# A change to a kernel

A Trainium2 kernel in Tile for eight cores. Each change is traced through the code before it is run; then its result is given, and at the end why.

## The inputs

From the reference program:

~~~python
D_MODEL = 1024
BATCH = 1
SEQ = 256
DEPTH = 1
MIX_WIDTH = D_MODEL
MOBA_HEAD_DIM = 64
MOBA_WIDTH = MIX_WIDTH // 2
MOBA_HEADS = MOBA_WIDTH // MOBA_HEAD_DIM
MOBA_BLOCK = 256
MOBA_TOPK = 3
MOBA_Q_CHUNK = 64
GDN_HEAD_DIM = 128
GDN_WIDTH = MIX_WIDTH - MOBA_WIDTH
GDN_HEADS = GDN_WIDTH // GDN_HEAD_DIM
GDN_CONV = 4
GDN_CHUNK = 64
N_GROUPS = 4
EXPERTS_PER_GROUP = 8
EXPERT_TOPK = 2
EXPERT_FF = D_MODEL // 4
RMS_EPS = 1e-6
IN_SPLITS = (MOBA_WIDTH, MOBA_WIDTH, MOBA_WIDTH, 3 * GDN_WIDTH, GDN_WIDTH, GDN_HEADS, GDN_HEADS)
IN_PROJ_WIDTH = 3 * MOBA_WIDTH + 4 * GDN_WIDTH + 2 * GDN_HEADS
kernel_name = 'hybrid_moba_gdn_hmoe'
_drawn_inputs = setup_float32
def setup_float32(seed: int = 0) -> dict:
    key = jax.random.key(0)
    ks = jax.random.split(key, 16)
    f32 = jnp.float32
    D = D_MODEL
    x = jax.random.normal(ks[0], (BATCH, SEQ, D), f32)
    attn_norm = 1.0 + 0.02 * jax.random.normal(ks[1], (DEPTH, D), f32)
    w_in = jax.random.normal(ks[2], (DEPTH, D, IN_PROJ_WIDTH), f32) * D ** -0.5
    conv_w = jax.random.normal(ks[3], (DEPTH, GDN_CONV, 3 * GDN_WIDTH), f32) * GDN_CONV ** -0.5
    A_log = jnp.log(jax.random.uniform(ks[4], (DEPTH, GDN_HEADS), f32, 1.0, 16.0))
    dt = jnp.exp(jax.random.uniform(ks[5], (DEPTH, GDN_HEADS), f32, np.log(1e-3), np.log(1e-1)))
    dt_bias = dt + jnp.log(-jnp.expm1(-dt))
    gdn_norm = 1.0 + 0.02 * jax.random.normal(ks[6], (DEPTH, GDN_HEAD_DIM), f32)
    w_out = jax.random.normal(ks[7], (DEPTH, MIX_WIDTH, D), f32) * MIX_WIDTH ** -0.5
    ffn_norm = 1.0 + 0.02 * jax.random.normal(ks[8], (DEPTH, D), f32)
    w_group = jax.random.normal(ks[9], (DEPTH, D, N_GROUPS), f32) * D ** -0.5
    w_router = jax.random.normal(ks[10], (DEPTH, D, N_GROUPS * EXPERTS_PER_GROUP), f32) * D ** -0.5
    w_gate = jax.random.normal(ks[11], (DEPTH, N_GROUPS, EXPERTS_PER_GROUP, D, EXPERT_FF), f32) * D ** -0.5
    w_up = jax.random.normal(ks[12], (DEPTH, N_GROUPS, EXPERTS_PER_GROUP, D, EXPERT_FF), f32) * D ** -0.5
    w_down = jax.random.normal(ks[13], (DEPTH, N_GROUPS, EXPERTS_PER_GROUP, EXPERT_FF, D), f32) * EXPERT_FF ** -0.5
    final_norm = 1.0 + 0.02 * jax.random.normal(ks[14], (D,), f32)
    return {'x': x, 'attn_norm': attn_norm, 'w_in': w_in, 'conv_w': conv_w, 'A_log': A_log,
            'dt_bias': dt_bias, 'gdn_norm': gdn_norm, 'w_out': w_out, 'ffn_norm': ffn_norm,
            'w_group': w_group, 'w_router': w_router, 'w_gate': w_gate, 'w_up': w_up,
            'w_down': w_down, 'final_norm': final_norm}
def setup_float32(seed=0):
    import zlib
    import numpy as np
    out = dict(_drawn_inputs(seed))
    spreads = {}
    factors = {'gdn_norm': 3.486, 'final_norm': 8.219, 'ffn_norm': 3.303}
    for name, (base, spread) in spreads.items():
        noise = np.random.default_rng([zlib.crc32(name.encode()), seed]).standard_normal(out[name].shape)
        drawn = base * np.exp(spread * noise) if base else spread * noise
        out[name] = __import__('jax').numpy.asarray(drawn.astype(out[name].dtype))
    for name, factor in factors.items():
        out[name] = (out[name] * factor).astype(out[name].dtype)
    return out
def setup_inputs():
    return {k: jnp.asarray(v).astype(jnp.bfloat16) for k, v in setup_float32(0).items()}
~~~

## The kernel

This version passes the check below. Parts that the changes do not touch are left out, as marked.

~~~python
import contextlib
import ml_dtypes
import numpy as np
import concourse.bass as bass
from concourse import mybir
F32 = mybir.dt.float32
BF = mybir.dt.bfloat16
FH = mybir.dt.float16
OP = mybir.AluOpType
AF = mybir.ActivationFunctionType
AX = mybir.AxisListType
ET = mybir.EngineType
GROUP = [list(range(8))]
NEG = -1.0e30
CAP = 32
EPS = 1e-6
OFF = 512.0
def input_shard_spec():
    return {
        "w_gate": (None, ("core_a", "core_b"), "hbm", None, None),
        "w_up": (None, ("core_a", "core_b"), "hbm", None, None),
        "w_down": (None, ("core_a", "core_b"), "hbm", None, None),
    }
def _const_tables():
    r = np.arange(128)
    p, f = r[:, None], r[None, :]
    cols = {}
    cols["m8"] = ((p // 8 == f // 8) & (p < f)).astype(np.float32)
    cols["m8T"] = cols["m8"].T
    cols["m32T"] = ((p // 32 == f // 32) & (p // 8 > f // 8)).astype(np.float32)
    cols["m128T"] = (p // 32 > f // 32).astype(np.float32)
    cols["causal"] = np.where(f > p, NEG, 0.0)
    cols["upper_s"] = (p < f) + OFF * (p == f)
    cols["iota"] = np.broadcast_to(np.arange(CAP, dtype=np.float32)[None, :], (128, CAP))
    cols["tok4"] = (p % 32 == f % 32).astype(np.float32)
    for tt in range(2):
        cols[f"sel{tt}"] = (p % 16 + 16 * tt == r[None, :32]).astype(np.float32)
    off, at, parts = {}, 0, []
    for k, v in cols.items():
        off[k] = (at, v.shape[1])
        at += v.shape[1]
        parts.append(v)
    return np.ascontiguousarray(np.concatenate(parts, 1).astype(ml_dtypes.bfloat16)), off
def kernel(tc, ins, outs):
    nc = tc.nc
    out = outs[0]
    v, s, g, t = nc.vector, nc.scalar, nc.gpsimd, nc.tensor
    carr, coff = _const_tables()
    ctab = nc.inline_tensor(carr)
    def mm(o, l, r, start=True, stop=True, tp=None):
        t.matmul(o, lhsT=l, rhs=r, start=start, stop=stop, tile_position=tp)
    with tc.sbuf_pool(name="sb", bufs=1) as sb, contextlib.ExitStack() as es:
        def T(name, shape, dt=F32):
            return sb.tile(shape, dt, name=name)
        id_ = T("id_", [128, 128], BF)
        id16 = T("id16", [128, 128], FH)
        g16 = T("g16", [128, 128], FH)
        ident = id_[:]
        x_nat = T("x_nat", [128, 2, 1024], BF)
        ct = T("ct", list(carr.shape), BF)
        vec = T("vec", [16, 128], BF)
        w_k = T("w_k", [128, 8, 128], BF)
        w_q = T("w_q", [128, 8, 128], BF)
        w_v = T("w_v", [128, 8, 128], BF)
        w_n = T("w_n", [128, 8, 128], BF)
        w_ab = T("w_ab", [128, 8, 2, 4], BF)
        w_a2 = T("w_a2", [128, 8, 2, 1], BF)
        w_m = T("w_m", [128, 8, 128], BF)
        adr = T("adr", [128, 2, 4], BF)
        gnr = T("gnr", [128, 64], BF)
        wrg = T("wrg", [128, 8, 4], BF)
        wrr = T("wrr", [128, 8, 32], BF)
        wrs = T("wrs", [128, 36], BF)
        fnp = T("fnp", [128, 8], BF)
        w_row = T("w_row", [128, 1024], BF)
        w_o = T("w_o", [128, 8, 128], BF)
        x_sl = T("x_sl", [128, 2, 128], BF)
        wgu = T("wgu", [128, 4, 8, 512], BF)
        wd = T("wd", [128, 4, 2, 1024], BF)
        fin = T("fin", [128, 256], BF)
        xv = ins["x"][0].rearrange("(t p) d -> t p d", p=128)
        w_in = ins["w_in"][0].rearrange("(k p) c -> p k c", p=128)
        wov = ins["w_out"][0].rearrange("(a r p) c -> a p r c", a=2, p=64)
        fnv = ins["final_norm"].rearrange("(q c) -> q c", q=4)
        def wload(eng, dst, off, n):
            eng.dma_start(out=dst, in_=w_in[:, :, bass.ds(off, n)])
        cvs = T("cvs", [4, 1536], BF)
        ones = T("ones", [128, 128], BF)
        ones32 = T("ones32", [128, 128])
        nhalf = T("nhalf", [128, 2])
        phalf = T("phalf", [128, 2])
        idz = T("idz", [128, 256])
        id32 = idz[:, 0:128]
        raws = {nm: T("raw_" + nm, [128, 260], FH) for nm in ("gk", "gq", "gv")}
        with tc.manual_schedule(engines={ET.SP, ET.Activation, ET.Pool, ET.DVE}):
            v.memset(ones[:], 1.0)
            v.memset(ones32[:], 1.0)
            v.memset(nhalf[:], -0.5)
            v.memset(phalf[:], 0.5)
            for nm in raws:
                v.memset(raws[nm][:, 0:4], 0.0)
            v.memset(idz[:, 128:256], 0.0)
            nc.scalar.dma_start(out=x_nat[:, 0], in_=xv[0])
            nc.scalar.dma_start(out=x_nat[:, 1], in_=xv[1])
            nc.scalar.dma_start(out=vec[0:8], in_=ins["attn_norm"][0].rearrange("(k p) -> k p", p=128))
            wload(nc.scalar, w_ab[:].rearrange("p k a b -> p k (a b)"), 3584, 8)
            nc.gpsimd.affine_select(out=id_[:], in_=ones[:], pattern=[[1, 128]], compare_op=OP.is_equal, fill=0.0, base=0, channel_multiplier=-1)
            nc.gpsimd.dma_start(out=cvs[:], in_=ins["conv_w"][0])
            nc.gpsimd.dma_start(out=adr[:, 0], in_=ins["A_log"][0:1, :].partition_broadcast(128))
            nc.gpsimd.dma_start(out=adr[:, 1], in_=ins["dt_bias"][0:1, :].partition_broadcast(128))
            g.tensor_copy(id32, ident)
            g.tensor_copy(id16[:], ident)
            g.tensor_scalar(g16[:], ident, -1.0, 0.0, OP.mult, OP.add)
            pid_v = nc.vector.partition_id()
            half = pid_v % 2
            pidj = T("pidj", [128, 1])
            v.tensor_copy(pidj[:], ones32[:, bass.ds(half * 64, 1)])
            pid_g = nc.gpsimd.partition_id()
            pid = nc.sync.partition_id()
            h128 = (pid // 2) * 128
            head = pid_g // 2
            wload(nc.sync, w_k[:], 2048 + h128, 128)
            wload(nc.sync, w_q[:], 1536 + h128, 128)
            wload(nc.sync, w_v[:], 2560 + h128, 128)
            wload(nc.sync, w_n[:, :, 64:128], 3072 + pid * 64, 64)
            wload(nc.sync, w_n[:, :, 0:64], 1024 + pid * 64, 64)
            nc.sync.dma_start(out=ct[:], in_=ctab[:, :])
            nc.sync.dma_start(out=gnr[:], in_=ins["gdn_norm"][0:1, bass.ds((pid % 2) * 64, 64)].partition_broadcast(128))
            wload(nc.sync, w_m[:, :, 0:64], pid * 64, 64)
            wload(nc.sync, w_m[:, :, 64:128], 512 + pid * 64, 64)
            nc.sync.dma_start(out=fnp[:], in_=ins["ffn_norm"][0].rearrange("(p k) -> p k", p=128))
            nc.sync.dma_start(out=wrg[:], in_=ins["w_group"][0].rearrange("(p k) c -> p k c", p=128))
            nc.sync.dma_start(out=wrr[:], in_=ins["w_router"][0].rearrange("(p k) c -> p k c", p=128))
            nc.sync.dma_start(out=wgu[:, 0, :, 0:256], in_=ins["w_gate"][0, 0, 0].rearrange("(k p) f -> p k f", p=128))
            nc.sync.dma_start(out=wrs[:, 0:4], in_=ins["w_group"][0][bass.ds(pid * 128, 128), :])
            nc.sync.dma_start(out=wrs[:, 4:36], in_=ins["w_router"][0][bass.ds(pid * 128, 128), :])
            nc.sync.dma_start(out=w_row[0:64], in_=ins["w_out"][0][bass.ds(pid * 64, 64), :])
            nc.sync.dma_start(out=w_row[64:128], in_=ins["w_out"][0][bass.ds(512 + pid * 64, 64), :])
            nc.sync.dma_start(out=wgu[:, 0, :, 256:512], in_=ins["w_up"][0, 0, 0].rearrange("(k p) f -> p k f", p=128))
            nc.sync.dma_start(out=vec[8:16], in_=ins["ffn_norm"][0].rearrange("(k p) -> k p", p=128))
            nc.sync.dma_start(out=w_o[0:64], in_=wov[0][:, :, bass.ds(pid * 128, 128)])
            nc.sync.dma_start(out=w_o[64:128], in_=wov[1][:, :, bass.ds(pid * 128, 128)])
            nc.sync.dma_start(out=wgu[:, 1, :, 0:256], in_=ins["w_gate"][0, 0, 1].rearrange("(k p) f -> p k f", p=128))
            nc.sync.dma_start(out=wgu[:, 1, :, 256:512], in_=ins["w_up"][0, 0, 1].rearrange("(k p) f -> p k f", p=128))
            nc.sync.dma_start(out=wgu[:, 2, :, 0:256], in_=ins["w_gate"][0, 0, 2].rearrange("(k p) f -> p k f", p=128))
            nc.sync.dma_start(out=wgu[:, 2, :, 256:512], in_=ins["w_up"][0, 0, 2].rearrange("(k p) f -> p k f", p=128))
            nc.sync.dma_start(out=wgu[:, 3, :, 0:256], in_=ins["w_gate"][0, 0, 3].rearrange("(k p) f -> p k f", p=128))
            nc.sync.dma_start(out=wgu[:, 3, :, 256:512], in_=ins["w_up"][0, 0, 3].rearrange("(k p) f -> p k f", p=128))
            WDP = [(m, e) for m in range(2) for e in range(4)]
            for m, e in WDP[:2]:
                nc.sync.dma_start(out=wd[:, e, m], in_=ins["w_down"][0, 0, e, m * 128 : m * 128 + 128])
        def C(name, a=0, n=None):
            o, w = coff[name]
            return ct[:, o + a : o + (n if n is not None else w)]
        def pow_(o, i, e=nhalf):
            g.tensor_tensor(o, i, e[:, 0 : i.shape[1]], OP.pow)
        psA = tc.psum_pool(name="ps", bufs=1)
        es.enter_context(tc.manual_schedule(engines={ET.PE, ET.Activation, ET.DVE, ET.Pool}))
        with psA as ps:
            def P(name, shape=None, dt=F32, tag="b"):
                return ps.tile(shape or [128, 512], dt, name=name, tag=tag, bufs=5 if tag == "b" else 1)
            def warmup(n, name):
                p = P(name, tag="kk")
                for _ in range(n):
                    mm(p[:, 0:128], ones[:], ones[:])
            warm = T("warm", [128, 1])
            s.activation(warm[:], ones32[:, 0:1], AF.Tanh)
            warmup(22, "wu0")
            cv = T("cv", [4, 3, 128], BF)
            g.tensor_copy(cv[:], cvs[:].rearrange("p (i c) -> p i c", i=3)[:, :, bass.ds(head * 128, 128)])
            ssx = T("ssx", [128, 3])
            junk = T("junk", [128, 2, 1024], BF)
            v.scalar_tensor_tensor(junk[:, 0], x_nat[:, 0], 1.0 / 1024, x_nat[:, 0], OP.mult, OP.mult, accum_out=ssx[:, 0:1])
            s.activation(junk[:, 1], x_nat[:, 1], AF.Square, scale=1.0 / 32, accum_out=ssx[:, 1:2])
            xh = T("xh", [128, 8, 256], FH)
            pvec = P("pvec", [128, 64], BF, tag="h0")
            xTp = [P(f"xTp{i}", [128, 2, 256], BF) for i in range(4)]
            anf = T("anf", [128, 8])
            vf = T("vf", [128, 12])
            KO = (2, 0, 3, 1, 6, 4, 7, 5)
            for tt in range(2):
                for i in range(8):
                    k = KO[i] if tt else i
                    t.transpose(xTp[k // 2][:, k % 2, tt * 128 : tt * 128 + 128], x_nat[:, tt, k * 128 : k * 128 + 128], ident)
                    if tt == 1 and i == 0:
                        t.transpose(pvec[:, 0:8], vec[0:8], id_[0:8, 0:8])
                        v.tensor_copy(anf[:], pvec[:, 0:8])
            for c in range(3):
                t.transpose(pvec[:, 8 + 4 * c : 12 + 4 * c], cv[:, c], id_[0:4, 0:4])
            rx = T("rx", [128, 2])
            g.tensor_scalar(ssx[:, 0:2], ssx[:, 0:2], EPS, 0.0, OP.add, OP.add)
            pow_(rx[:], ssx[:, 0:2])
            dr = T("dr", [128, 2, 128])
            g.tensor_copy(w_a2[:], w_ab[:, :, :, bass.ds(head, 1)])
            rx8 = T("rx8", [128, 2])
            adf = T("adf", [128, 2, 1])
            def mkh(k):
                if k in (2, 3, 6, 7):
                    v.tensor_scalar(xh[:, k], xTp[k // 2][:, k % 2], anf[:, k : k + 1], None, OP.mult)
                else:
                    s.activation(xh[:, k], xTp[k // 2][:, k % 2], AF.Copy, scale=anf[:, k : k + 1])
            for i in range(8):
                mkh(KO[i])
            DG = T("DG", [128, 12, 128], BF)
            v.tensor_copy(vf[:], pvec[:, 8:20])
            for tt in range(2):
                v.tensor_scalar(dr[:, tt], id32, rx[:, tt : tt + 1], None, OP.mult)
            def mkdg(e, i):
                if e is v:
                    for j in range(4 * i, 4 * i + 4):
                        v.tensor_scalar(DG[:, j], ident, vf[:, j : j + 1], None, OP.mult)
                else:
                    e.tensor_tensor(DG[:, 4 * i : 4 * i + 4], ident.unsqueeze(1).to_broadcast([128, 4, 128]), vf[:, 4 * i : 4 * i + 4].unsqueeze(2).to_broadcast([128, 4, 128]), OP.mult)
            mkdg(v, 1)
            def projT(p, w, ks_=range(8)):
                for i in ks_:
                    k = KO[i]
                    mm(p[:, 0:256], w[:, k], xh[:, k], start=i == 0, stop=i == 7)
            RB = T("RB", [128, 256])
            pab = [P(f"pab{i}", tag=f"h{i}") for i in range(2)]
            pgk = P("pgk")
            g.tensor_copy(adf[:], adr[:, :, bass.ds(head, 1)])
            pdu = P("pdu", tag="kk")
            rbp = [P("rbp", tag="kk"), P("rbp1")]
            def dum(n):
                for _ in range(n):
                    mm(pdu[:, 0:256], ident, x_nat[:, 0, 0:256])
            HS = [slice(0, 128), slice(128, 256)]
            def abp(k):
                for tt in range(2):
                    mm(pab[tt][:, 0:2], xh[:, KO[k], HS[tt]], w_a2[:, KO[k], :, 0], start=k == 0, stop=k == 7)
            dum(1)
            projT(pgk, w_k, range(6))
            abp(0)
            abp(1)
            abp(2)
            abp(3)
            mm(rbp[0][:, 0:128], ones32[:], dr[:, 0])
            projT(pgk, w_k, range(6, 8))
            mm(rbp[1][:, 0:128], ones32[:], dr[:, 1])
            for k in range(4, 8):
                abp(k)
            eA = T("eA", [128, 1])
            s.activation(eA[:], adf[:, 0], AF.Exp)
            fnt = T("fnt", [128, 16])
            fnf = fnt[:, 8:16]
            i8 = T("i8", [128, 128], BF)
            tk32 = T("tk32", [128, 128])
            mA = T("mA", [128, 2])
            g.tensor_scalar(mA[:], eA[:].to_broadcast([128, 2]), -1.0, 0.0, OP.mult, OP.add)
            mkdg(g, 0)
            nk = T("nk", [128, 2])
            fk = T("fk", [128, 2])
            def rawv(nm, p, c=slice(0, 256)):
                v.tensor_tensor(raws[nm][:, 4 + c.start : 4 + c.stop], p[:, c], RB[:, c], OP.mult)
            def conv(nm, i, p, c=slice(0, 256)):
                for j in range(4):
                    mm(p[:, 0 : c.stop - c.start], DG[:, 4 * i + j], raws[nm][:, 1 + j + c.start : 1 + j + c.stop], start=j == 0, stop=j == 3)
            aa = T("aa", [128, 2, 2])
            er = T("er", [128, 2, 2])
            tb = T("tb", [128, 2])
            gm = T("gm", [128, 2, 2])
            def mkrk(tt):
                s.activation(RB[:, HS[tt]], rbp[tt][:, 0:128], AF.Copy)
                v.tensor_tensor(raws["gk"][:, 4 + tt * 128 : 132 + tt * 128], pgk[:, HS[tt]], RB[:, HS[tt]], OP.mult)
            def mkaa(tt):
                s.activation(er[:, 0, tt : tt + 1], pab[tt][:, 0:1], AF.Abs, scale=rx[:, tt : tt + 1], bias=adf[:, 1])
            mkrk(0)
            mkrk(1)
            mkaa(0)
            mkaa(1)
            s.activation(gm[:, 0], er[:, 0], AF.Exp, scale=-1.0)
            for tt in range(2):
                v.tensor_scalar(aa[:, tt], pab[tt][:, 0:2], rx[:, tt : tt + 1], None, OP.mult)
            v.tensor_scalar(er[:, 1], aa[:, :, 0], adf[:, 1], 0.0, OP.add, OP.max)
            pgq = P("pgq")
            projT(pgq, w_q, range(3))
            pck = [P(f"pck{i}") for i in range(2)]
            thk = T("thk", [128, 256])
            ks = T("a_gk", [128, 256], FH)
            for tt in range(2):
                conv("gk", 1, pck[tt], HS[tt])
            for tt in range(2):
                s.activation(thk[:, HS[tt]], pck[tt][:, 0:128], AF.Tanh, scale=0.5)
                v.scalar_tensor_tensor(ks[:, HS[tt]], thk[:, HS[tt]], 1.0, pck[tt][:, 0:128], OP.add, OP.mult)
            projT(pgq, w_q, range(3, 8))
            kk = P("kk", tag="kk")
            kd = [kk[:, 0:128], kk[:, 128:256]]
            for tt in range(2):
                mm(kd[tt], ks[:, HS[tt]], ks[:, HS[tt]])
            pgv = P("pgv")
            s.activation(gm[:, 1], er[:, 1], AF.Exp, scale=mA[:, 0:1])
            s.activation(tb[:], aa[:, :, 1], AF.Tanh, scale=0.5)
            tq = T("tq", [128, 256])
            s.activation(tq[:], pgq[:, 0:256], AF.Copy)
            dec = T("dec", [128, 2])
            g.tensor_scalar(dec[:], gm[:, 0], 1.0, 0.0, OP.add, OP.add)
            g.tensor_tensor(dec[:], dec[:], mA[:], OP.pow)
            dd = T("dd", [128, 2, 128])
            jd = T("jd", [128, 2, 128])
            def mkjd(tt):
                v.scalar_tensor_tensor(jd[:, tt], kd[tt], 4 * EPS, id32, OP.add, OP.mult, accum_out=nk[:, tt : tt + 1])
            for tt in range(2):
                v.tensor_scalar(dd[:, tt], id32, dec[:, tt : tt + 1], gm[:, 1, tt : tt + 1], OP.mult, OP.mult)
            mkjd(0)
            mkjd(1)
            bsel = T("bsel", [128, 2])
            g.tensor_scalar(bsel[:], tb[:], 1.0, 0.5, OP.add, OP.mult)
            g.tensor_tensor(raws["gq"][:, 4:260], tq[:], RB[:], OP.mult)
            mkdg(g, 2)
            rg = P("rg")
            rg0 = P("rg0", tag="h0")
            zv = T("zv", [128, 2, 128], FH)
            st = {"mv": zv}
            projT(pgv, w_v, range(2))
            mm(rg0[:, HS[0]], ones32[:], dd[:, 0])
            mm(rg[:, HS[1]], ones32[:], dd[:, 1])
            projT(pgv, w_v, range(2, 8))
            tv = T("tv", [128, 256])
            s.activation(tv[:], pgv[:, 0:256], AF.Copy)
            g.tensor_tensor(raws["gv"][:, 4:260], tv[:], RB[:], OP.mult)
            ntp = P("ntp", [128, 256], FH)
            pcq = P("pcq")
            pnat = P("pnat")
            def pn(tt, ks_=range(8)):
                for k in ks_:
                    mm(pnat[:, HS[tt]], xh[:, k, HS[tt]], w_n[:, k, 0:128], start=k == 0, stop=k == 7)
            early = {
                "cq": lambda: conv("gq", 0, pcq),
                "Pa": lambda: pn(0, range(4)),
                "Pb": lambda: pn(0, range(4, 8)),
                "Pe": lambda: pn(1, range(4)),
                "Pf": lambda: pn(1, range(4, 8)),
                "Mz": lambda: projT(st["m"], w_m, range(4)),
                "e01": lambda: v.tensor_tensor_scan(E[:, 128:256], rg[:, 128:256], idz[:, 128:256], E[:, 127:128], OP.mult, OP.add),
                "M0": lambda: projT(st["m"], w_m, range(4, 6)),
                "M1": lambda: projT(st["m"], w_m, range(6, 8)),
            }
            SCHED = ["", "cq Pa n32", "c e01 Pb", "Pe", "", "q2 Pf n128 ff", "cv Mz", "M0", "M1 q3 sk es", "v2 wc0 m", "m2 s0", "zv0", "s1 s2 nd1", "s3", "", "vt k01 nd k0 nd0", "", "", "k1 zv1 z1", "k2 z2 s4", "k3 k4", "k5 w0", "nn", "w1 pt", "w2 w3", "pv", "wc2", "xs", "", ""]
            for n in SCHED[0].split():
                early[n]()
            st["m"] = P("pm")
            E = T("E", [128, 384])
            Nh = [T(f"Nh{i}", [128, 128], FH) for i in range(2)]
            v.reciprocal(fk[:], nk[:])
            v.tensor_tensor_scan(E[:, 0:128], rg0[:, 0:128], id32, 0.0, OP.mult, OP.add)
            v.tensor_tensor(fk[:], bsel[:], fk[:], OP.mult)
            v.tensor_tensor_scan(E[:, 256:384], rg[:, 128:256], id32, 0.0, OP.mult, OP.add)
            v.scalar_tensor_tensor(Nh[0][:], kd[0], fk[:, 0:1], E[:, 0:128], OP.mult, OP.mult)
            v.scalar_tensor_tensor(Nh[1][:], kd[1], fk[:, 1:2], E[:, 256:384], OP.mult, OP.mult)
            i16 = id16[:]
            N8, N8T, IN8T, N32T, N128T = [None] * 2, [None] * 2, [None] * 2, [None] * 2, [None] * 2
            for i in range(2):
                t.transpose(ntp[:, HS[i]], Nh[i][:], i16)
                tl = T(f"ns{i}", [128, 5, 128], FH)
                N8[i], N8T[i], IN8T[i], N32T[i], N128T[i] = (tl[:, j] for j in range(5))
                v.tensor_tensor(N8[i], Nh[i][:], C("m8"), OP.mult)
            for i in range(2):
                v.tensor_tensor(N8T[i], ntp[:, HS[i]], C("m8T"), OP.mult)
            for i in range(2):
                v.tensor_tensor(IN8T[i], i16, N8T[i], OP.subtract)
            Es = T("Es", [128, 2, 128])
            N = T("N", [128, 128], FH)
            Nn = T("Nn", [128, 128], FH)
            Nd = T("Nd", [128, 2, 128])
            Ns = [T(f"Ns{i}", [128, 128], FH) for i in range(2)]
            Nl = [T(f"Nl{i}", [128, 128], FH) for i in range(2)]
            sk = T("sk", [128, 2])
            vn = T("vn", [128, 2, 128], FH)
            PQ = T("PQ", [128, 384], FH)
            eq = T("eq", [128, 2])
            nat = T("nat", [128, 2, 128])
            zg = T("zg", [128, 2, 64])
            qT = T("qT", [64, 256], FH)
            kT = T("kT", [64, 256], FH)
            qs = T("a_gq", [128, 256], FH)
            vs = T("a_gv", [128, 256], FH)
            def f_q2():
                th = T("th_gq", [128, 256])
                s.activation(th[:], pcq[:, 0:256], AF.Tanh, scale=0.5)
                v.scalar_tensor_tensor(qs[:], th[:], 1.0, pcq[:, 0:256], OP.add, OP.mult)
            def f_q3():
                qsq = T("qsq", [128, 256], BF)
                s.activation(qsq[:], qs[:], AF.Square)
                st["qsq"] = qsq
            def f_cv():
                st["cv"] = P("pcv")
                conv("gv", 2, st["cv"])
            def f_v2():
                th = T("th_gv", [128, 256])
                s.activation(th[:], st["cv"][:, 0:256], AF.Tanh, scale=0.5)
                v.scalar_tensor_tensor(vs[:], th[:], 1.0, st["cv"][:, 0:256], OP.add, OP.mult)
            def f_zv(tt):
                return lambda: s.activation(zv[:, tt], pnat[:, HS[tt]], AF.Copy, scale=rx[:, tt : tt + 1])
            def f_es():
                g.tensor_tensor(Es[:, 0], E[:, 0:128], id32, OP.subtract)
                g.tensor_tensor(Es[:, 1], E[:, 256:384], id32, OP.subtract)
            def f_z1():
                zt = T("zt", [128, 2, 64])
                s.activation(zt[:], zv[:, :, 64:128], AF.Tanh, scale=0.5)
                gnf = T("gnf", [128, 64])
                g.tensor_scalar(gnf[:], gnr[:], 0.5, 0.0, OP.mult, OP.add)
                g.tensor_tensor(zg[:], zv[:, :, 64:128], gnf[:].unsqueeze(1).to_broadcast([128, 2, 64]), OP.mult)
                st["zt"] = zt
            def f_z2():
                v.scalar_tensor_tensor(zg[:], st["zt"][:], 1.0, zg[:], OP.add, OP.mult)
            def f_m():
                s.activation(qT[:], st["m"][0:64, 0:256], AF.Copy)
            def f_m2():
                v.tensor_tensor(kT[:], st["m"][64:128, 0:256], RB[64:128], OP.mult)
            def f_qk(b):
                def f():
                    if b == 0:
                        st["qk"] = P("qk")
                    p = st["qk"]
                    if b < 3:
                        mm(p[:, b * 128 : b * 128 + 128], ks[:, (b // 2) * 128 : (b // 2) * 128 + 128], qs[:, ((b + 1) // 2) * 128 : ((b + 1) // 2) * 128 + 128])
                    else:
                        for tt in range(2):
                            mm(p[:, 384 + tt : 385 + tt], st["qsq"][:, tt * 128 : tt * 128 + 128], ones[:, 0:1])
                return f
            def f_qk2():
                p = st["qk"]
                v.tensor_scalar(eq[:], p[:, 384:386], 128 * EPS / 4, 128 * EPS * EPS, OP.mult, OP.add)
                v.scalar_tensor_tensor(PQ[:, 0:256], p[:, 0:256], fk[:, 0:1], E[:, 0:256], OP.mult, OP.mult)
            def f_qk3():
                v.scalar_tensor_tensor(PQ[:, 256:384], st["qk"][:, 256:384], fk[:, 1:2], E[:, 256:384], OP.mult, OP.mult)
            def f_vt():
                p = P("vtp", [128, 512], FH)
                for tt in range(2):
                    t.transpose(p[:, tt * 128 : tt * 128 + 128], vs[:, tt * 128 : tt * 128 + 128], i16)
                for tt in range(2):
                    s.activation(vn[:, tt], p[:, tt * 128 : tt * 128 + 128], AF.Copy, scale=sk[:, tt : tt + 1])
            def f_sc(b):
                def f():
                    if b == 0:
                        st["sc"] = P("sc")
                    sc = st["sc"]
                    q, k = (b + 1) // 2, b // 2
                    o = sc[:, b * 128 : b * 128 + 128]
                    mm(o, qT[:, q * 128 : q * 128 + 128], kT[:, k * 128 : k * 128 + 128], stop=b == 1)
                    if b != 1:
                        mm(o, ident, C("causal"), start=False)
                return f
            def f_sc2():
                sc = st["sc"]
                mx = T("mx", [128, 2])
                v.tensor_reduce(mx[:, 0:1], sc[:, 0:128], AX.X, OP.max)
                v.tensor_reduce(mx[:, 1:2], sc[:, 128:384], AX.X, OP.max)
                nmx = T("nmx", [128, 2])
                v.scalar_tensor_tensor(nmx[:], mx[:], -0.125, rx[:], OP.mult, OP.mult)
                st["nmx"] = nmx
            def f_sc3():
                sc = st["sc"]
                nmx = st["nmx"]
                pe_ = T("pe_", [128, 384], FH)
                rs = T("rs", [128, 2])
                s.activation(pe_[:, 0:128], sc[:, 0:128], AF.Exp, bias=nmx[:, 0:1], scale=rx8[:, 0:1], accum_out=rs[:, 0:1])
                s.activation(pe_[:, 128:384], sc[:, 128:384], AF.Exp, bias=nmx[:, 1:2], scale=rx8[:, 1:2], accum_out=rs[:, 1:2])
                rr = T("rr", [128, 2])
                st["pe"], st["rr"], st["rs"] = pe_, rr, rs
            def f_pt():
                ptp = P("ptp", [128, 512], FH)
                for b in range(3):
                    t.transpose(ptp[:, b * 128 : b * 128 + 128], st["pe"][:, b * 128 : b * 128 + 128], i16)
                pT = T("pT", [128, 384], FH)
                s.activation(pT[:], ptp[:, 0:384], AF.Copy)
                st["pT"] = pT
                v.reciprocal(st["rr"][:], st["rs"][:])
            def f_pv():
                pT, mv, rr = st["pT"], st["mv"], st["rr"]
                p = P("pam")
                mm(p[:, 0:64], pT[:, 0:128], mv[:, 0, 0:64])
                mm(p[:, 64:128], pT[:, 128:256], mv[:, 0, 0:64], stop=False)
                mm(p[:, 64:128], pT[:, 256:384], mv[:, 1, 0:64], start=False)
                for tt in range(2):
                    v.tensor_scalar(nat[:, tt, 0:64], p[:, tt * 64 : tt * 64 + 64], rr[:, tt : tt + 1], None, OP.mult)
            wrw = T("wrw", [128, 8, 72], BF)
            wrh, wrl = wrw[:, :, 0:36], wrw[:, :, 36:72]
            Wc = T("Wc", [128, 36])
            xsT = T("xsT", [128, 256], BF)
            wsl = T("wsl", [128, 2, 36], BF)
            def f_wc0():
                wrf = T("wrf", [128, 8, 36])
                g.tensor_tensor(wrf[:, :, 0:4], wrg[:], fnp[:].unsqueeze(2).to_broadcast([128, 8, 4]), OP.mult)
                g.tensor_tensor(wrf[:, :, 4:36], wrr[:], fnp[:].unsqueeze(2).to_broadcast([128, 8, 32]), OP.mult)
                g.tensor_copy(wrh, wrf[:])
                g.tensor_tensor(wrl, wrf[:], wrh, OP.subtract)
                wsf = T("wsf", [128, 36])
                g.tensor_tensor(wsf[:], wrs[:], fnf[:, bass.ds(pid_g, 1)].to_broadcast([128, 36]), OP.mult)
                g.tensor_copy(wsl[:, 0], wsf[:])
                g.tensor_tensor(wsl[:, 1], wsf[:], wsl[:, 0], OP.subtract)
            wrT = T("wrT", [128, 8, 128], BF)
            def f_wc1(a):
                def f():
                    p = P(f"wrp{a}", [128, 2, 128], BF)
                    for k in range(2):
                        t.transpose(p[:, k], w_row[:].rearrange("p (d k) -> p k d", k=8)[:, 2 * a + k], ident)
                    s.activation(wrT[:, 2 * a : 2 * a + 2], p[:], AF.Copy)
                return f
            def f_xs():
                p2 = P("xsp", [128, 1024], BF)
                for tt in range(2):
                    t.transpose(p2[:, tt * 128 : tt * 128 + 128], x_sl[:, tt], ident)
                s.activation(xsT[:], p2[:, 0:256], AF.Copy)
            def f_wc2():
                p = P("wcp")
                for k in range(8):
                    mm(p[:, 0:72], wrT[:, k], wrw[:, k], start=k == 0, stop=k == 7)
                v.tensor_reduce(Wc[:], p[:, 0:72].rearrange("p (a b) -> p b a", a=2), AX.X, OP.add)
            def f_nd():
                v.scalar_tensor_tensor(N[:], kk[:, 256:384], fk[:, 0:1], E[:, 128:256], OP.mult, OP.mult)
            def f_nn():
                p = P("nnp", [128, 256], FH)
                t.transpose(p[:, 0:128], N[:], i16)
                s.activation(Nn[:], p[:, 0:128], AF.Copy)
            def f_nd2(i):
                def f():
                    v.scalar_tensor_tensor(Nd[:, i], kd[i], fk[:, i : i + 1], Es[:, i], OP.mult, OP.mult)
                    g.tensor_copy(Ns[i][:], Nd[:, i])
                    g.tensor_tensor(Nl[i][:], Nd[:, i], Ns[i][:], OP.subtract)
                return f
            def f_c():
                g.tensor_scalar(rx8[:], rx[:], 0.125, 0.0, OP.mult, OP.add)
                g.tensor_scalar(i8[:], ident, 0.125, 0.0, OP.mult, OP.add)
                g.tensor_copy(tk32[:], C("tok4"))
                g.tensor_copy(x_sl[:], x_nat[:, :, bass.ds(pid_g * 128, 128)])
            def f_sk():
                g.tensor_scalar(sk[:], nk[:], 1.0 / 16, 0.0, OP.mult, OP.add)
                pow_(sk[:], sk[:], phalf)
            def f_ff():
                p = P("pvec3", [128, 64], BF)
                t.transpose(p[:, 0:16], vec[:], id_[0:16, 0:16])
                s.activation(fnt[:], p[:, 0:16], AF.Copy)
            def f_n32():
                for i in range(2):
                    v.tensor_tensor(N32T[i], ntp[:, HS[i]], C("m32T"), OP.mult)
            def f_n128():
                for i in range(2):
                    v.tensor_tensor(N128T[i], ntp[:, HS[i]], C("m128T"), OP.mult)
            def f_k01():
                mm(kk[:, 256:384], ks[:, HS[0]], ks[:, HS[1]])
            items = {
                "cv": f_cv, "v2": f_v2, "vt": f_vt, "sk": f_sk, "q2": f_q2, "q3": f_q3, "es": f_es, "n32": f_n32, "n128": f_n128,
                "ff": f_ff, "c": f_c, "m": f_m, "m2": f_m2, "nd0": f_nd2(0), "nd1": f_nd2(1), "zv0": f_zv(0), "zv1": f_zv(1),
                "s0": f_sc(0), "s1": f_sc(1), "s2": f_sc(2), "s3": f_sc2, "s4": f_sc3, "k01": f_k01, "nd": f_nd, "nn": f_nn,
                "k0": f_qk(0), "k1": f_qk(1), "k2": f_qk(2), "k3": f_qk(3), "k4": f_qk2, "k5": f_qk3, "pt": f_pt, "z1": f_z1, "z2": f_z2,
                "w0": f_wc1(0), "w1": f_wc1(1), "w2": f_wc1(2), "w3": f_wc1(3), "xs": f_xs, "wc0": f_wc0, "wc2": f_wc2, "pv": f_pv,
            }
            for n in SCHED[1].split():
                (items[n] if n in items else early[n])()
            fill = [[items[n] if n in items else early[n] for n in line.split()] for line in SCHED[2:]]
            def filler():
                if fill:
                    for f in fill.pop(0):
                        f()
            def evac(name, p, i, neg=False):
                a = T(f"{name}_{i}", [128, 256], FH)
                if i == 0:
                    if neg:
                        v.tensor_scalar(a[:], p[:, 0:256], -1.0, None, OP.mult)
                    else:
                        v.tensor_copy(a[:], p[:, 0:256])
                else:
                    s.activation(a[:], p[:, 0:256], AF.Copy, scale=-1.0 if neg else 1.0)
                return a[:, 0:128], a[:, 128:256]
# ... lines 567 to 593 left out
            for lv, NT in (("a", N32T), ("b", N128T)):
                M, Q = [0, 0], [0, 0]
# ... lines 596 to 615 left out
            R, Z = [0, 0], [0, 0]
            def rmm(i):
                p = P(f"pr{i}", tag=f"h{i}")
                mm(p[:, 0:128], g16[:], i16, stop=False)
                mm(p[:, 0:128], i16, X[i][1], start=False, stop=False)
                mm(p[:, 0:128], Ns[i][:], X[i][1], start=False, stop=False)
                mm(p[:, 0:128], Nl[i][:], X[i][1], start=False)
                R[i] = T(f"R{i}", [128, 128], FH)
                if i == 0:
                    v.tensor_scalar(R[i][:], p[:, 0:128], -1.0, None, OP.mult)
                else:
                    s.activation(R[i][:], p[:, 0:128], AF.Copy, scale=-1.0)
            def zmm(i):
                p = P(f"pz{i}", tag=f"h{i}")
                mm(p[:, 0:128], i16, X[i][0], stop=False)
                mm(p[:, 0:128], R[i][:], X[i][0], start=False)
                Z[i] = T(f"Z{i}", [128, 128], FH)
                if i == 0:
                    v.tensor_copy(Z[i][:], p[:, 0:128])
                else:
                    s.activation(Z[i][:], p[:, 0:128], AF.Copy)
            def dummy(n, name):
                p = P(name, tag="kk")
                for _ in range(n):
                    mm(p[:, 0:256], ident, xh[:, 0])
# ... lines 641 to 654 left out
            TT = T("TT", [128, 128], FH)
# ... lines 656 to 708 left out
            PAD = 0
# ... lines 710 to 726 left out
            for m, e in WDP[2:]:
                nc.sync.dma_start(out=wd[:, e, m], in_=ins["w_down"][0, 0, e, m * 128 : m * 128 + 128])
            nc.sync.dma_start(out=fin[:], in_=bass.AP(fnv.tensor, fnv.offset, [[256, 4], [0, 32], [1, 256]]))
            i0 = cc.remote_dma_broadcast_einops(x2a[0][:], x2n[0][:], remote_sem=cc.sems[3], repeat="R p f -> S p R f")
# ... lines 731 to 737 left out
        with tc.psum_pool(name="pm", bufs=8) as pm:
            def PM(name, shape=None, dt=F32):
                return pm.tile(shape or [128, 512], dt, name=name, tag="m")
            yp = [[None] * 2, [None] * 2]
            def resid(tt):
                for hf in range(2):
                    yp[tt][hf] = PM(f"yp{tt}{hf}")
                    mm(yp[tt][hf][:].rearrange("p (r c) -> p r c", r=4), i8[:], x2a[tt][:, hf * 4 : hf * 4 + 4], stop=False)
            L = T("L", [128, 2, 36])
# ... lines 747 to 779 left out
            G = T("G", [128, 2, 4, CAP], BF)
            iob = iota[:].unsqueeze(1).to_broadcast([128, 8, CAP])
            def onehot(src):
                v.tensor_tensor(G[:].rearrange("p a e c -> p (a e) c"), iob, src.unsqueeze(2).to_broadcast([128, 8, CAP]), OP.is_equal)
# ... lines 784 to 794 left out
            def load_over(eng):
                nc.reg_load(oregs[eng], ovf[0:1, 0:1].bitcast(mybir.dt.int32))
# ... lines 797 to 806 left out
            def TS(name, *args):
                if name not in shared:
                    shared[name] = T(name, *args)
                return shared[name]
            def experts(tag, first):
# ... lines 812 to 831 left out
                for m in range(2):
                    for k in range(8):
                        for e in range(4):
                            w = wgu[:, e, k].rearrange("p (g f) -> p g f", g=2)[:, :, m * 128 : m * 128 + 128]
                            mm(ph[m][32 * e : 32 * e + 32, 0:256].rearrange("p (g f) -> p g f", g=2), xg[:, k, 32 * e : 32 * e + 32], w, start=k == 0, stop=k == 7, tp=(0, 32 * e))
                rsl = TS("rsl", [128, 1])
# ... lines 838 to 851 left out
                W = TS("W", [128, 2, 4, CAP], BF)
                WT = TS("WT", [128, 2, 128], BF)
                pt = PM("pT" + tag, [128, 1024], BF)
                for m in range(2):
                    s.activation(th[:, HS[m]], ph[m][:, 0:128], AF.Tanh, scale=rsl[:])
                def chain(m):
                    v.scalar_tensor_tensor(th[:, HS[m]], th[:, HS[m]], 1.0, ph[m][:, 0:128], OP.add, OP.mult)
                    v.tensor_tensor(hid[:, HS[m]], th[:, HS[m]], ph[m][:, 128:256], OP.mult)
                pd = []
                def down(m, hf):
                    if m == 0:
                        pd.append(PM(f"pd{tag}{hf}"))
                    for e in range(4):
                        mm(pd[hf][32 * e : 32 * e + 32, :], hT[:, m, 32 * e : 32 * e + 32], wd[:, e, m, hf * 512 : hf * 512 + 512], start=m == 0, stop=m == 1, tp=(0, 32 * e))
                chain(0)
                t.transpose(pt[:, HS[0]], hid[:, HS[0]], ident)
                s.activation(hT[:, 0], pt[:, HS[0]], AF.Copy)
                if first:
                    resid(0)
# ... lines 871 to 873 left out
                down(0, 1)
                t.transpose(pt[:, HS[1]], hid[:, HS[1]], ident)
                s.activation(hT[:, 1], pt[:, HS[1]], AF.Copy)
                if first:
                    resid(1)
# ... lines 879 to 893 left out
                for tt in range(2):
                    for hf in range(2):
                        if first:
                            mm(yp[tt][hf][:], WT[:, tt], ye[:, hf * 512 : hf * 512 + 512], start=False)
                        else:
                            px_ = PM(f"px{tag}{hf}{tt}")
                            mm(px_[:], WT[:, tt], ye[:, hf * 512 : hf * 512 + 512])
                            xs_ = TS(f"xs{tt}", [128, 512])
                            s.activation(xs_[:], px_[:], AF.Copy)
                            v.tensor_tensor(yp[tt][hf][:], yp[tt][hf][:], xs_[:], OP.add)
# ... lines 904 to 932 left out
            s.activation(jf[:], pz[:, 0:256], AF.Square, scale=1.0 / 32, accum_out=sf[:])
            pt = PM("pt")
            mm(pt[:, 0:1], tk32[:], sf[:])
            v.tensor_tensor(zf[:], pz[:, 0:256], fin[:], OP.mult)
            rf = T("rf", [128, 1])
            v.tensor_scalar(rf[:], pt[:, 0:1], EPS, None, OP.add)
            pow_(rf[:], rf[:])
            ot = T("ot", [128, 256], BF)
# ... lines 941 to 951 left out
~~~

## The check

Each version is built for the chip and then run in the instruction-level simulator with its race detector on. The run must end, and the outputs must be finite and agree with the reference within bounds. A version can fail by a data race, a semaphore race, a deadlock, NaN or inf, wrong values, a read of memory that it has not written, or a refusal by the build. The simulator fills memory that was never written with NaN and refuses most reads of bytes that still belong to an earlier tile. Tile gives a tile its slot at its first write; tiles of one tag take their slots in the order in which the code first writes them, while other ready work may be reordered; a deadlock over slots is found when the kernel is built. The race detector takes semaphore waits and drains, with what follows from them, as order. Queue order serves between TensorE's matmuls and transposes, except in the row-tile case below; on another engine it does not order a compute instruction's write after an earlier compute instruction's read, whatever the distance. It also counts as data races, when nothing orders them, two engines on one PSUM bank and 32-partition quadrant, reads included; two matmuls from different row tiles of one tiling mode into one bank and quadrant; and two Pool instructions in which different Q7 cores both read or both write the same 16 partitions, the cores being counted from each operand's start partition. A wait on an engine's compute instruction covers its earlier compute instructions. Most reads of SBUF or PSUM bytes last written under another tensor's name are refused, padding included.

## Change 1, to the kernel above

~~~diff
--- before.py
+++ after.py
@@ -336,7 +336,7 @@
                 "M0": lambda: projT(st["m"], w_m, range(4, 6)),
                 "M1": lambda: projT(st["m"], w_m, range(6, 8)),
             }
-            SCHED = ["", "cq Pa n32", "c e01 Pb", "Pe", "", "q2 Pf n128 ff", "cv Mz", "M0", "M1 q3 sk es", "v2 wc0 m", "m2 s0", "zv0", "s1 s2 nd1", "s3", "", "vt k01 nd k0 nd0", "", "", "k1 zv1 z1", "k2 z2 s4", "k3 k4", "k5 w0", "nn", "w1 pt", "w2 w3", "pv", "wc2", "xs", "", ""]
+            SCHED = ["", "cq Pa n32", "c e01 Pb", "Pe", "", "q2 Pf n128", "cv Mz", "M0", "M1 q3 sk es", "v2 m", "m2 s0", "zv0", "s1 s2 nd1", "s3", "", "vt k01 nd k0 nd0 wc0", "", "", "k1 zv1 z1", "k2 z2 s4", "k3 k4", "k5 w0", "nn ff", "w1 pt", "w2 w3", "pv", "wc2", "xs", "", ""]
             for n in SCHED[0].split():
                 early[n]()
             st["m"] = P("pm")
~~~

### Trace

1. The diff holds one hunk, the `SCHED` list.
   - Entry 5 goes from `"q2 Pf n128 ff"` to `"q2 Pf n128"`.
   - Entry 9 goes from `"v2 wc0 m"` to `"v2 m"`.
   - Entry 15 gains `wc0` at its end: `"vt k01 nd k0 nd0 wc0"`.
   - Entry 22 goes from `"nn"` to `"nn ff"`.
   - `ff` touches the PSUM tile `pvec3` (tag `b`, 5 slots), `vec`, `id_` and `fnt`. `wc0` touches the SBUF tiles `wrf`, `wrw`, `wsf`, `wsl` and reads `wrg`, `wrr`, `fnp`, `wrs`, `fnf`.
   - No shape, pool, tag or semaphore is altered.

2. How the list runs. `SCHED[0]` and `SCHED[1]` are called directly. Then `fill = [[...] for line in SCHED[2:]]`, and `filler()` does `fill.pop(0)`, calling each function left to right.
   - First trip: entry 2, `c e01 Pb`.
   - Fourth trip: entry 5, now without `ff`.
   - Eighth trip: entry 9, now `v2 m`.
   - Fourteenth trip: entry 15, ending in `wc0`.
   - Twenty-first trip: entry 22, `nn ff`.
   
   The calls to `filler()` are in omitted lines, but `pop(0)` fixes the relative order wherever they stand. Before the change `ff` (5) precedes `wc0` (9). After it `wc0` (15) precedes `ff` (22), by seven trips.

3. Moving `ff`: does anyone consume its product before entry 22? It does `t.transpose(p[:, 0:16], vec[:], id_[0:16, 0:16])` and `s.activation(fnt[:], p[:, 0:16], AF.Copy)`. The product is `fnt`, and `fnf = fnt[:, 8:16]` is a view of the same tile. The printed reader of `fnf` is in `f_wc0`: `g.tensor_tensor(wsf[:], wrs[:], fnf[:, bass.ds(pid_g, 1)].to_broadcast([128, 36]), OP.mult)`. That reader now comes at entry 15. The question stays open until other writers of `fnt` are checked.

4. Is there another writer of `fnt` before entry 15? The name is created by `fnt = T("fnt", [128, 16])`, which writes nothing. The early transpose of `vec[0:8]` goes to `pvec` and is evacuated by `v.tensor_copy(anf[:], pvec[:, 0:8])`, a different tile. The copy `v.tensor_copy(vf[:], pvec[:, 8:20])` also goes elsewhere. No printed memset or DMA names `fnt`. The `fnp` load of `ffn_norm` fills `fnp`, which feeds only the `wrf` products. Thus the only printed writer is the ScalarE copy in `f_ff`. The omitted ranges inside this block define later matrix work; none is shown to write `fnt`.

5. Could dependency tracking or reordering put the write first? Tracking follows program order: the read at entry 15 has no earlier write to wait on, and the later ScalarE write becomes a write after that read. The `es.enter_context(tc.manual_schedule(engines={ET.PE, ET.Activation, ET.DVE, ET.Pool}))` region also names both engines involved. So Pool reads 8 fp32 columns, one chosen by `pid_g`, that nothing has written. For cores 0 to 7 the chosen column is `fnt[:, 8]` to `fnt[:, 15]`; every one is unwritten, so all eight cores are affected. As a slot comes with the first write, the read even precedes the tile's slot.

6. What follows downstream? `wsf` would carry the bad value into `wsl[:, 0]` and `wsl[:, 1]`. The consumer of `wsl` is in omitted lines, but the faulty read itself comes earlier than any use.

7. The other operands of `wc0` at entry 15. `wrg`, `wrr`, `fnp` and `wrs` come from `nc.sync.dma_start` lines far above, under their own names. Its outputs `wrh`, `wrl` are wanted by `wc2` at entry 26, after entry 15. All its instructions are Pool with SBUF operands, and the Trainium skill's GPSIMD rule bars only PSUM. This part closes.

8. The slots of tag `b` around entry 22. `nn` takes `nnp`, evacuated at once by `s.activation(Nn[:], p[:, 0:128], AF.Copy)`. `ff` takes `pvec3`, evacuated at once by the `fnt` copy. Entry 23 then opens `wrp1` and `ptp`. Longer holders such as `sc` and `qk` have had their printed last reads at `s4` (entry 19) and `k5` (entry 21). Each added tile frees on its own evacuation, so no slot cycle appears in the printed lines. `vec[8:16]` was loaded by the sync queue, and a later read of it is no worse.

9. Weighing. The read of `fnf` before `ff` is certain on every core and every schedule, since the list order fixes it. The expected report is a read of unwritten memory. A build refusal or cycle over the tile without a slot is the lesser possibility, and NaN would only be the consequence of the read. The forecast is a failure by reading `fnt` before its first write.

Verdict before the run: it reads memory that it has not written, or goes out of bounds (chance of passing: 3 in 100).

### Result

The version read memory that it had not written, or went out of bounds.

~~~text
concourse.bass_interp.WorkerFailure: Worker process crashed during simulation: 1 (exit code 1), 2 (exit code 1), 3 (exit code 1), 4 (exit code 1), 5 (exit code 1), 6 (exit code 1), 7 (exit code 1), 8 (exit code 1)
Worker 1 raised RuntimeError: Attempt to read data for sbuf tensor fnt_316 (id: 55) accessed memory that's uninitialized
(The other workers' errors are in this exception's `raised`, and on stderr.)
~~~

## Trying a fix

Steps 3 and 5 found this: the uninitialized tensor `fnt_316` is `fnt`, read through `fnf` in `f_wc0`, on all eight workers. A repair must put `ff` before `wc0`; moving `wc0` behind `ff` in entry 22 keeps both late and adds no PSUM tile.

~~~diff
--- before.py
+++ after.py
@@ -337,5 +337,5 @@
                 "M1": lambda: projT(st["m"], w_m, range(6, 8)),
             }
-            SCHED = ["", "cq Pa n32", "c e01 Pb", "Pe", "", "q2 Pf n128", "cv Mz", "M0", "M1 q3 sk es", "v2 m", "m2 s0", "zv0", "s1 s2 nd1", "s3", "", "vt k01 nd k0 nd0 wc0", "", "", "k1 zv1 z1", "k2 z2 s4", "k3 k4", "k5 w0", "nn ff", "w1 pt", "w2 w3", "pv", "wc2", "xs", "", ""]
+            SCHED = ["", "cq Pa n32", "c e01 Pb", "Pe", "", "q2 Pf n128", "cv Mz", "M0", "M1 q3 sk es", "v2 m", "m2 s0", "zv0", "s1 s2 nd1", "s3", "", "vt k01 nd k0 nd0", "", "", "k1 zv1 z1", "k2 z2 s4", "k3 k4", "k5 w0", "nn ff wc0", "w1 pt", "w2 w3", "pv", "wc2", "xs", "", ""]
             for n in SCHED[0].split():
                 early[n]()
~~~

The copy into `fnt` now precedes the Pool read of `fnf`, so the read has a writer to wait for. `wrw` is still complete before `wc2` in entry 26. The order of PSUM tiles stays that of the failing version, which was built. The new risk is a left-out reader of `wsl` before entry 22; its likely partner `xsT` is written only at entry 27, so that risk is small. Chance of passing: 93 in 100.

The patched version passed the check.

The pass confirms that the read of `fnt` now follows its write, and that no left-out reader needed `wsl` before entry 22, which the forecast had guessed; the patched version was not run on a chip. The patch cures the fault. It gives up `wc0` in entry 15; by the code, `ff` placed just before it there would also put the write first (not run).

## Why change 1 failed

The deciding rule is the check's: memory must be written before it is read. That `wc0` came first follows from the code, since `filler()` takes the entries in list order. In the original kernel the protection was `ff` in entry 5 and `wc0` in entry 9.

A chip would be harmed as well (not run): by the code `wsf` would take leftover SBUF bytes in place of the norm weights, and both halves of `wsl` are made from it.

The trace in hindsight. The forecast of the trace was right. Steps 2 to 5 decided it. One count in step 5 is false: "Pool reads 8 fp32 columns" should be one column on each core, by `bass.ds(pid_g, 1)`; the forecast does not depend on it. Step 4 ("none is shown to write `fnt`") rested on left-out lines, and the result settles it: nothing had filled the bytes read. Step 6 left the consumer of `wsl` open. Step 8's conclusion held: a deadlock over slots is found when the kernel is built, and the failing version got as far as the simulation. The patched version keeps that order of PSUM tiles and passed.

To carry over. When a list of named work items is reordered, pair each item's reads, views included, with the item that writes them, and confirm in list order that the writer still comes first.
